# A change to a kernel

A Trainium2 kernel in raw Bass. Each change is traced through the code before it is run; then its result is given, and at the end why.

## The inputs

From the reference program:

~~~python
D_MODEL = 1024
BATCH = 1
SEQ = 256
DEPTH = 1
GRID_W = 64
ATTN_HEADS = 8
HEAD_DIM = 64
ATTN_WIDTH = ATTN_HEADS * HEAD_DIM
WIN_ROWS = 8
WIN_COLS = 16
Q_COLS = 16
BAND_COLS = 2 * WIN_COLS
CONV_WIDTH = D_MODEL - ATTN_WIDTH
CONV_K = 31
IN_WIDTH = 3 * ATTN_WIDTH + 2 * CONV_WIDTH
N_EXPERTS = 16
EC_CAPACITY_FACTOR = 2
EXPERT_FF = 2048
NORM_EPS = 1e-6
CTX_LEN = 256
N_ADA = 6
DIFF_HEADS = 8
DIFF_DH = 64
Q_W = 2 * DIFF_HEADS * DIFF_DH
K_W = 2 * DIFF_HEADS * DIFF_DH
V_W = DIFF_HEADS * 2 * DIFF_DH
ATTN_OUT = V_W
Q_BLK = 128
ROPE_BASE = 10000.0
SGU_CHUNK = 128
SGU_GROUPS = 8
SGU_W = 1024
SGU_GROUP_W = SGU_W // SGU_GROUPS
Z_W = 2 * SGU_W
GATE_W = 2 * D_MODEL
IN_W = Q_W + K_W + V_W + Z_W + GATE_W
PEER_HEADS = 8
PEER_N_KEYS = 128
PEER_N_EXPERTS = PEER_N_KEYS * PEER_N_KEYS
PEER_TOPK = 16
PEER_PK_DIM = 128
PEER_Q_DIM = 2 * PEER_PK_DIM
PEER_BLK = 128
RMS_EPS = 1e-6
_drawn_inputs = setup_inputs
def setup_inputs(seed=0):
    out = dict(first_inputs(seed))
    for name, value in second_inputs(seed + 1).items():
        if name != "x":
            out[name + "_2"] = value
    return out
def setup_inputs(seed=0):
    import zlib
    import numpy as np
    out = dict(_drawn_inputs(seed))
    spreads = {}
    factors = {'rpb': 3.313,
     'conv_ln_g': 3.01,
     'conv_ln_b': 3.164,
     'attn_out_g': 3.298,
     'conv_out_g': 3.202,
     'norm2_g': 4.326,
     'g_pre_mix_2': 6.353,
     'g_post_mix_2': 7.188,
     'g_pre_ffn_2': 2.728,
     'g_post_ffn_2': 8.0,
     'b_gate_2': 8.0,
     'lambda_q1_2': 4.053,
     'lambda_k1_2': 2.784,
     'lambda_q2_2': 8.0,
     'lambda_k2_2': 8.0,
     'subln_g_2': 8.0,
     'sgu_ln_g_2': 8.0,
     'sgu_ln_b_2': 8.0,
     'sgu_b_2': 8.0}
    for name, (base, spread) in spreads.items():
        noise = np.random.default_rng([zlib.crc32(name.encode()), seed]).standard_normal(out[name].shape)
        drawn = base * np.exp(spread * noise) if base else spread * noise
        out[name] = __import__('jax').numpy.asarray(drawn.astype(out[name].dtype))
    for name, factor in factors.items():
        out[name] = (out[name] * factor).astype(out[name].dtype)
    return out
~~~

## The kernel

This version passes the check below. Parts that the changes do not touch are left out, as marked.

~~~python
import concourse.bass as bass
import concourse.mybir as mybir
import numpy as np
F32 = mybir.dt.float32
U32 = mybir.dt.uint32
ALU = mybir.AluOpType
ACT = mybir.ActivationFunctionType
AX = mybir.AxisListType.X
MULT, ADD, SUB, MAX, EQ = ALU.mult, ALU.add, ALU.subtract, ALU.max, ALU.is_equal
NS = 6
SLOT = 4096
NARENA = 25904
# ... lines 13 to 36 left out
    def hit(self, owner, kind, *key, also=(), by=1):
        assert self.owner.setdefault(kind, owner) == owner, kind
        self.n[kind] = self.n.get(kind, 0) + by
        for name in ((kind, *key), *also):
            if self.dry:
                assert name not in self.value, name
                self.value[name] = kind, self.n[kind]
            else:
                assert self.value[name] == (kind, self.n[kind]), name
        return self.sem(kind), by
# ... lines 47 to 49 left out
    def wait_ge(self, *event):
        if event and not self.ev.dry:
            kind, n = self.ev.value[event]
            if self.seen.get(kind, 0) < n:
                self.eng.wait_ge(self.ev.sem(kind), n)
                self.seen[kind] = n
    def hit(self, *event, also=(), by=1):
        return self.ev.hit(self.own, *event, also=also, by=by)
    def step(self, ins):
        self.n += 1
        ins.then_inc(self.ev.sem(self.own), 1)
    def wait_step(self):
        if self.seen.get(self.own, 0) < self.n:
            self.eng.wait_ge(self.ev.sem(self.own), self.n)
            self.seen[self.own] = self.n
# ... lines 65 to 72 left out
        self.of = {}
        self.start()
    def start(self):
        self.ids, self.n, self.last = list(range(8)), 0, {}
# ... lines 77 to 81 left out
        before = self.last.get(b, ())
        self.last[b] = group
        self.of[group] = b
        return b, before
    def at(self, *group):
        return self.of.get(group, 0)
def build(nc, D, out):
    from contextlib import ExitStack
    ctx = ExitStack()
    with ctx:
        PK = ctx.enter_context(nc.sbuf_tensor("PK", [128, NPACK], F32))
        AR = ctx.enter_context(nc.sbuf_tensor("AR", [128, NARENA + NS * SLOT], F32))
        PS = ctx.enter_context(nc.psum_tensor("PS", [128, 8, 512], F32))
        ev = Events(lambda name: ctx.enter_context(nc.semaphore(name)))
        banks = Banks()
# ... lines 97 to 99 left out
        def ar(off, *shape):
            n = 1
            for s in shape:
                n *= s
            t = AR[:, off:off + n]
            if len(shape) == 2:
                return t.rearrange("p (a b) -> p a b", a=shape[0])
            if len(shape) == 3:
                return t.rearrange("p (a b c) -> p a b c", a=shape[0], b=shape[1])
            return t
        ident, ones = pk("ident"), pk("ones")
# ... lines 111 to 116 left out
        X, XN, HT, MOD, SM = ar(0, 2, 1024), ar(2048, 2, 1024), ar(4096, 8, 256), ar(6144, 48, 2), ar(6240, 208)
# ... lines 118 to 123 left out
        ss1, ssc, ssa, ss2, lm, ss3, ss4 = small(2), small(2), small(2), small(2), small(4), small(2), small(2)
        COL = small(64).rearrange("p (q j) -> p q j", q=8)
        lam, ssx, smv, ss2b = small(4), small(2), small(8), small(1)
# ... lines 127 to 136 left out
        TMPR, MX, LS, BIAS = ar(o + 9472, 256), ar(o + 9728, 32), ar(o + 9760, 16), ar(o + 9776, 8, 512)
# ... lines 138 to 140 left out
        LATER, OH = ar(o, 8, 384), ar(o + 4096, 2, 512)
        FIRST = ar(NARENA - 1280, 8, 128)
        XS = [(FIRST if e < 4 else LATER)[:, :, 32 * (e % 4 if e < 4 else e - 4):][:, :, 0:32] for e in range(16)]
        PLACES = [o, o + 5120, 4096]
# ... lines 145 to 152 stand in the diff
        CR, BD, REP, msk = ar(o + 640, 512), ar(SPARE + 4096, 16, 32), ar(o + 1152, 2, 4, 32), ar(o + 1472, 2)
        HCT, CX = ar(o + 1536, 8, 256), ar(o + 3584, 2, 1024)
# ... lines 155 to 161 left out
        BB = BU
        o = W0 + 4096
# ... lines 164 to 170 stand in the diff
        G1, G2, OO, Y2 = ar(o + 10240, 1024), ar(W0, 1024), XN, [ar(o + 8192, 1024), ar(o + 5120, 1024)]
        work = [(a, h) for a in range(2) for h in range(8)]
        Q1 = o + 4096
        QP = [ar(o + 14336, 16, 128), ar(o, 16, 128)]
# ... lines 175 to 184 left out
        PAIRS = ["q", "k", "v", "z0", "z2", "ga", "gs"]
        QX2 = QX.rearrange("p a h t -> p a (h t)")
# ... lines 187 to 192 stand in the diff
        COUNT = {P6: 10, SA: 11, SB: 12, SA0: 6, SA1: 7, S50: 0, S51: 1}
        IN = {}
        def weight(name, n):
            return D[name][n].rearrange("p (j n) -> p j n", j=8)
        def mixer_order():
            todo = []
            def do(text):
# ... lines 200 to 216 stand in the diff
                if 1 <= s <= 8:
# ... lines 218 to 229 stand in the diff
                             + [("cmb", s - 1)] * (9 <= s < 17) + [("exp", s)] * (s < 16) + [("ao", s - 3)] * (s >= 11))
            def steps(*groups):
# ... lines 232 to 250 stand in the diff
                    90: [("back", 1)], 94: [("bke", 1), ("gain2",), ("gain2p",)], 99: [("gain2e",)]}
# ... lines 252 to 256 left out
            for n in range(257):
# ... lines 258 to 275 left out
                if n == 253:
                    todo.append(("part", 1))
            assert not late
# ... lines 279 to 288 stand in the diff
            for dc in range(4):
                pieces = [(m, n, q) for m, q in AHEAD[dc] for n in range(2)]
                total, done = len(pieces), 0
                for b in range(16):
# ... lines 293 to 299 stand in the diff
                        for x in news:
                            todo.append(("pre", pre, *x))
# ... lines 302 to 314 left out
            todo += [("bias",), ("spread", 3, 3), ("biasb",)]
            return todo
        PHASE = expert_order()
# ... lines 318 to 330 stand in the diff
                elif (stage, *x) == ("rt0", 8):
                    new = {o + 16384: ("used", "wq", 0, 1), o + 18432: ("used", "wq", 0, 1), W0 + 2048: ("used", "wq", 3, 0)}
                free.update(new)
# ... lines 334 to 340 left out
        def tensor(pe, w):
            banks.start()
            def turn(by, tag, src, strided, a, *after, second=None):
# ... lines 344 to 654 left out
            def down(dc, i, blk):
# ... lines 656 to 667 left out
                x.then_inc(*w.hit("mm", *key, also=[("used", *key)] + [("mm", "eo", dc, q)] * (blk == 3)))
            def spread(dc, i):
# ... lines 670 to 679 left out
                x.then_inc(*w.hit("mm", "spread", dc, i, also=[("mm", "y", dc)] * (i == 3)))
            def quarter_turn(dc):
                b, before = banks.use("half", dc)
                w.wait_ge(*before)
# ... lines 684 to 690 stand in the diff
                r = PAIRS.index(m)
                for a in range(2):
                    b, before = banks.use("part", m, n, q, a)
# ... lines 694 to 698 left out
                    if a == 0:
                        x.then_inc(*w.hit("mm", "part", m, n, q, a))
# ... lines 701 to 711 left out
                x.then_inc(*w.hit("mm", "part", m, n, q, 1, also=[("used", *key)] if n else ()))
            def bias_pairs():
# ... lines 714 to 717 left out
                pe.matmul(PS[:, b, :], PAIRSUM, BIASB, start=True, stop=True).then_inc(*w.hit("mm", "bias4"))
# ... lines 719 to 734 left out
            def norm_turn(a):
                for tag, j in (("turned", 6), ("moved", 7)):
                    b, before = banks.use(tag, "h3", a)
                    w.wait_ge(*before)
                    w.wait_ge("xn4", a)
                    pe.transpose(PS[:, b, 0:128], XN[:, a, j * 128:(j + 1) * 128], ident).then_inc(*w.hit("mm", tag, "h3", a))
                if a == 0:
                    keep_busy("turn", n=2)
            def rope(x, n, a):
# ... lines 744 to 755 stand in the diff
                for n in range(2):
                    b, before = to[n]
                    w.wait_ge(*before)
                    p = slice(32 * (2 * n + a), 32 * (2 * n + a) + 32)
                    pe.matmul(PS[:, b, :], same32[p, r:r + 1].broadcast_to([32, 128]), BIASB[p, :], start=True, stop=False)
                w.wait_ge("in", *key)
                for event in h2m[a]:
                    w.wait_ge(*event)
# ... lines 764 to 770 stand in the diff
                    w.wait_ge(*before)
                    w.wait_ge("zn", a)
# ... lines 773 to 775 left out
                    x.then_inc(*w.hit("mm", "zmix", a, q))
            def zturn(a):
                turn("copied", "sg", U[:, a, :], False, a, ("zmix", a, 1))
            def bs(n, a):
                tokens(("bs", n, a), ("w_bs", n, a), SGT[a], 0, [("copied", "sg", a, 1)], True)
            def att_scores(ix):
# ... lines 782 to 785 left out
                w.wait_ge("kq", "q", 1, a)
# ... lines 787 to 818 left out
            def ba(n, a):
# ... lines 820 to 909 left out
            mine = {"norm_turn": norm_turn, "rope": rope, "rest": rest, "bs": bs, "zmix": zmix,
# ... lines 911 to 916 left out
        def vector(v, w):
            def rstd1(tag, dst, src, n, eps, *after):
                for event in after:
                    w.wait_ge(*event)
                v.tensor_scalar(dst, src, 1.0 / n, eps, MULT, ADD).then_inc(*w.hit("mean", tag))
            def rstd2(tag, dst):
                w.wait_ge("root", tag)
                v.reciprocal(dst, dst).then_inc(*w.hit("rstd", tag))
# ... lines 925 to 987 left out
                        v.tensor_scalar(AT[:, a, h * 64:(h + 1) * 64], PS[:, banks.at("at", h, 1), a * 64:(a + 1) * 64],
                                        LS[:, 2 * h + a:2 * h + a + 1], None, MULT).then_inc(*w.hit("at", h, a))
# ... lines 990 to 1124 left out
                v.tensor_copy(COL[:, 7, :], MOD[:, 24:32, 0]).then_inc(*w.hit("col"))
# ... lines 1126 to 1160 left out
            w.wait_ge("in", "final_g")
# ... lines 1162 to 1167 left out
            def gathered(dc, i):
# ... lines 1169 to 1172 left out
                v.tensor_copy(EO[:, i % 2, :], PS[:, BH + i % 2, 0:256]).then_inc(*w.hit("eo", dc, QUADS[dc][i]))
# ... lines 1174 to 1176 left out
                v.tensor_tensor(x, x, PS[:, YB[2 + dc % 2], a * 256:(a + 1) * 256], ADD).then_inc(*w.hit("x2", dc, a))
            def gained(dc, a):
# ... lines 1179 to 1185 stand in the diff
                v.tensor_tensor(HT[:, 2 * dc:2 * dc + 2, :], PS[:, banks.at("half", dc), :].rearrange("p (j t) -> p j t", j=2),
                                COL[:, 0, 2 * dc:2 * dc + 2].unsqueeze(2).broadcast_to([128, 2, 256]), MULT).then_inc(*w.hit("half", dc))
# ... lines 1188 to 1194 stand in the diff
            def first_sums():
                for a in range(2):
                    w.wait_ge("sumsq", "x3", 2, a)
                    w.wait_ge("sumsq", "x4", 2, a)
# ... lines 1199 to 1204 left out
            def bias_sum():
                w.wait_ge("mm", "part", LAST_PART[0], 1, LAST_PART[1], 1)
                v.tensor_copy(BIASB, PS[:, BB, :]).then_inc(*w.hit("bsum"))
            def bias_block():
                w.wait_ge("mm", "bias4")
                w.wait_ge("in", "b_gate")
                v.tensor_tensor(BIASB, PS[:, banks.at("bias4"), :], BGT, ADD).then_inc(*w.hit("bsum", 4, also=[("bias4",), ("biasb",)]))
            def both_norms(a):
                s3, s4 = ss3[:, a:a + 1], ss4[:, a:a + 1]
                w.wait_ge("sumsq", "x3", 3, a)
                w.wait_ge("pre8", a)
                w.step(v.scalar_tensor_tensor(s8[:, a:a + 1], s3, 1e-6, s8a[:, a:a + 1], MULT, ADD))
                w.wait_ge("sumsq", "x4", 3, a)
                w.wait_step()
# ... lines 1219 to 1225 stand in the diff
                elif stage == "spread":
# ... lines 1227 to 1242 left out
            both_norms(0)
            gained(3, 1)
# ... lines 1245 to 1276 stand in the diff
                w4 = src.rearrange("p (h q i f) -> p h q i f", h=8, q=2, i=2)
                r4 = RT[:, r, :].rearrange("p (h q i f) -> p h q i f", h=8, q=2, i=2)
# ... lines 1279 to 1281 left out
                w.step(v.tensor_tensor(w4[:, :, :, 1, :], w4[:, :, :, 1, :], sb, MULT))
# ... lines 1283 to 1305 stand in the diff
                    w.wait_ge("mm", "zmix", a, q)
                    for g in range(4 * q, 4 * q + 4):
                        u = U[:, a, g * 128:(g + 1) * 128]
                        i = v.scalar_tensor_tensor(u, PS[:, banks.at("zmix", a, q), (g % 4) * 128:(g % 4 + 1) * 128],
                                                   pk("sgub")[:, g:g + 1], u, ADD, MULT)
                    i.then_inc(*w.hit("zmix", a, q))
            def bs(n, a):
                w.wait_ge("mm", "bs", n, a)
                w.wait_ge("z", "gs", n, a)
                v.tensor_tensor(Y[:, a, n * 512:(n + 1) * 512], TMPG[:, a, n * 512:(n + 1) * 512], PS[:, banks.at("bs", n, a), :],
                                MULT).then_inc(*w.hit("bs", n, a))
            def att_exp(ix):
# ... lines 1318 to 1320 left out
                    w.step(v.tensor_reduce(d[:, q:q + 1], PS[:, banks.at("exp", ix, q), :], AX, MAX))
                    w.wait_step()
                    v.tensor_scalar(d[:, 2 + q:3 + q], d[:, q:q + 1], -0.125, None, MULT).then_inc(*w.hit("dm", ix, q))
            def att_combine(ix):
                ls = LSUM[:, 2 * ix:2 * ix + 2]
                w.wait_ge("exp", ix, 1)
# ... lines 1327 to 1333 left out
                v.scalar_tensor_tensor(AA[:, ix % 2, :], PP[:, ix % 2, 0, :], ls[:, 0:1], TT, MULT, SUB).then_inc(*w.hit("cmb", ix))
            def row_of(tag, col):
                if tag == "g1":
                    w.wait_ge("mm", "bs", 1, 0)
# ... lines 1338 to 1361 left out
                v.tensor_tensor(o3, o3, SSO[:, a * 8:a * 8 + 8].unsqueeze(2).broadcast_to([128, 8, 128]), MULT).then_inc(*w.hit("on", a))
# ... lines 1363 to 1365 left out
            def bae(n, a):
# ... lines 1367 to 1370 left out
                v.tensor_tensor(g, g, PS[:, banks.at("ba", n, a), :], MULT).then_inc(*w.hit("ba", n, a))
# ... lines 1372 to 1374 left out
            def ope(n, a):
# ... lines 1376 to 1380 left out
            def up1(a):
# ... lines 1382 to 1386 left out
            def up2(a):
# ... lines 1388 to 1391 left out
            def fn1(a):
                rstd1(("x5", a), ss6[:, a:a + 1], ss6[:, a:a + 1], 1024, 1e-6, ("sumsq", "x5", a))
            def fn2(a):
# ... lines 1395 to 1465 left out
            def row(ix, k):
                a, h = work[ix]
                off, _ = ROWS[ix, k]
                rows = AR[:, off:off + 1024]
# ... lines 1470 to 1472 left out
            def rt5(ix):
# ... lines 1474 to 1484 left out
                if ix == 15:
                    for k in range(12, 16):
                        v.tensor_scalar(LAST[:, k - 12, :], ident, GT[:, ix, k:k + 1], None, MULT).then_inc(*w.hit("gated_row", k))
            def part(a):
                w.wait_ge("mm", "row", 8 * a + 7, 5 if a else 7)
                for g in (1, 3):
                    v.tensor_copy(PART[:, g, :], PS[:, ACC[a][g], :]).then_inc(*w.hit("part_b", a, g, also=[("part", a, g)]))
            def leave(a):
                w.wait_ge("row", "g2", 1)
                for m in range(2):
                    b = banks.at("leave", a, m)
                    w.wait_ge("sumsq", "out", a, m)
# ... lines 1497 to 1502 left out
                rstd2(("out", a), SMX[:, a, 2:3])
                w.wait_ge("rstd", ("out", a))
                for m in range(2):
# ... lines 1506 to 1512 stand in the diff
                    "norm_turn": norm_turn,
                    "fte": ffn_turn, "qse": query_mean, "rt1": rt1, "rt2": rt2, "rt3": rt3, "rt4": rt4, "row": row, "rt5": rt5, "part": part, "leave": leave}
# ... lines 1515 to 1517 left out
        def scalar(act, w):
            def root(tag, dst):
                w.wait_ge("mean", tag)
                act.activation(dst, dst, ACT.Sqrt).then_inc(*w.hit("root", tag))
            def row_square(tag, a, ss):
                act.activation(XN[:, a, :], X[:, a, :], ACT.Square, accum_out=ss).then_inc(*w.hit("sumsq", tag, a))
            def copied(tag, dst, a):
                for q in range(2):
                    w.wait_ge("mm", "copied", tag, a, q)
                    act.copy(dst[:, 4 * q:4 * q + 4, :], PS[:, banks.at("copied", tag, a, q), :].rearrange("p (j t) -> p j t", j=4)).then_inc(
# ... lines 1528 to 1541 left out
            def softmax(i):
                for h in (2 * i, 2 * i + 1):
                    w.wait_ge("mx", h)
                    for a in range(2):
                        act.activation(S1[:, h % 4, a, :], S1[:, h % 4, a, :], ACT.Exp, bias=MX[:, 16 + 2 * h + a:17 + 2 * h + a],
                                       accum_out=LS[:, 2 * h + a:2 * h + a + 1]).then_inc(*w.hit("soft", h, a))
# ... lines 1548 to 1628 left out
            def context_value(n, a):
                w.wait_ge("mm", "vc", n, a)
                act.copy(VC[:, a, n * 512:(n + 1) * 512], PS[:, banks.at("vc", n, a), :]).then_inc(*w.hit("vc", n, a))
            for e in range(16):
# ... lines 1633 to 1644 left out
                if e < 4:
                    j = 2 * e + 1
                    w.wait_ge("mm", "xsa", j)
                    act.activation(LATER[:, j, :], PS[:, banks.at("xsa", j), 0:384], ACT.Copy, scale=pk("g2")[:, j:j + 1]).then_inc(
                        *w.hit("xsa", j))
                w.wait_ge("mm", "hdt", e)
                act.copy(HDT[e].rearrange("p a b -> p (a b)"), PS[:, BH, :]).then_inc(*w.hit("hdt", e))
                if e == 1:
# ... lines 1653 to 1655 left out
                    for a in range(2):
                        act.activation(CX[:, a, :], IN["ctx",][:, a, :], ACT.Square, accum_out=ssx[:, a:a + 1]).then_inc(
                            *w.hit("sumsq", "cx", a))
                    root("cx", ssx)
            def squares(dc, a):
                f = slice(dc * 256, (dc + 1) * 256)
                s3 = ss3[:, a:a + 1] if dc == 3 else SQ3[:, a, dc:dc + 1]
# ... lines 1663 to 1683 stand in the diff
                        squares(x[0], a)
                        gained_squares(x[0], a)
                elif stage == "piece":
# ... lines 1687 to 1698 left out
            def norm_turn(a):
                w.wait_ge("mm", "moved", "h3", a)
                act.activation(HT[:, 7, a * 128:(a + 1) * 128], PS[:, banks.at("moved", "h3", a), 0:128],
# ... lines 1702 to 1712 stand in the diff
                    if m == "z2":
                        i = act.activation(d, d, ACT.Gelu, accum_out=smv[:, 2 * a + n:2 * a + n + 1])
                    else:
                        i = act.activation(d, d, ACT.Gelu if m == "z0" else ACT.Sigmoid)
                    i.then_inc(*w.hit("z", m, n, a))
# ... lines 1718 to 1729 stand in the diff
            def att_exp(ix):
                for q in range(2):
# ... lines 1732 to 1734 left out
                    act.activation(PP[:, ix % 2, q, :], PS[:, banks.at("exp", ix, q), :], ACT.Exp, bias=DM[:, ix, 2 + q:3 + q], scale=0.125,
                                   accum_out=LSUM[:, 2 * ix + q:2 * ix + q + 1]).then_inc(*w.hit("exp", ix, q))
            def att_combine(ix):
                w.wait_ge("lsl", ix)
                w.wait_ge("exp", ix, 1)
                if ix:
                    w.wait_ge("cmb", ix - 1)
# ... lines 1742 to 1747 stand in the diff
            def att_out(ix):
                a, h = work[ix]
# ... lines 1750 to 1753 left out
                act.activation(PS[:, b, 0:128], PS[:, b, 0:128], ACT.Square, accum_out=SSO[:, a * 8 + h:a * 8 + h + 1]).then_inc(
                    *w.hit("osq", ix))
            def ope(n, a):
                b = banks.at("y2sq", n, a)
                w.wait_ge("y2", n, a)
                act.activation(PS[:, b, :], PS[:, b, :], ACT.Square, accum_out=ssy[:, 2 * a + n:2 * a + n + 1]).then_inc(
                    *w.hit("y2sq", n, a))
            def up2(a):
# ... lines 1762 to 1765 left out
            def qm(h, a):
# ... lines 1767 to 1769 left out
                w.wait_ge("bs", 1, h // 4)
                act.copy(d, PS[:, banks.at("qp", h, a), 0:256].rearrange("p (q t) -> p q t", q=2)).then_inc(*w.hit("qp", h, a))
# ... lines 1772 to 1774 left out
                act.activation(SQP[:, i % 2, :].rearrange("p (q t) -> p q t", q=2), d, ACT.Square).then_inc(*w.hit("qsq", h, a))
            def rt4(ix):
                w.wait_ge("smx", ix)
                act.activation(GT[:, ix, :], BV[:, ix, :], ACT.Exp, bias=SMX[:, ix, 0:1], accum_out=SMX[:, ix, 1:2]).then_inc(
                    *w.hit("gate", ix))
            def back(a):
                for q in range(2):
                    w.wait_ge("mm", "hb", a, q)
                    act.copy(HB[:, a, q * 512:(q + 1) * 512], PS[:, banks.at("hb", a, q), :]).then_inc(*w.hit("hb", a, q))
# ... lines 1784 to 1794 left out
            def last_row(k):
# ... lines 1796 to 1800 left out
                act.activation(LAST[:, k - 12, :], LAST[:, k - 12, :], ACT.Copy, scale=one).then_inc(*w.hit("last", k))
            def part(a):
                w.wait_ge("mm", "row", 8 * a + 7, 5 if a else 7)
                for g in (0, 2):
                    act.copy(PART[:, g, :], PS[:, ACC[a][g], :]).then_inc(*w.hit("part_a", a, g, also=[("part", a, g)]))
            def leave(a):
# ... lines 1807 to 1809 left out
                for m in range(2):
                    w.wait_ge("mm", "leave", a, m)
# ... lines 1812 to 1818 stand in the diff
                    "fte": ffn_turn, "qme": qm, "qse": lambda h, a: root(("q", 8 * a + h), RQ[:, a, 2 * h:2 * h + 2]), "rt4": rt4, "bke": back, "act": weights, "last": last_row, "part": part, "leave": leave}
            for stage, *x in ORDER:
                if stage in mine:
                    mine[stage](*x)
        def gpsimd(pool, w):
# ... lines 1824 to 1842 left out
            def row(ix, k):
                off, free = ROWS[ix, k]
                w.wait_ge("ei", ix)
                w.wait_ge(*free)
# ... lines 1847 to 1852 left out
        def sync(sp, w):
            user, turn, ids = {}, [0], [list(range(NS))]
# ... lines 1855 to 1875 left out
            first = iter((5, 2, 3, 1, 0, 4, 5, 2, 0, 3, 4, 5, 1, 2, 3, 4, 5, 0, 1, 2, 3, 4, 5, 0, 1))
# ... lines 1877 to 1931 left out
            for stage, *x in PHASE:
                if stage == "pre":
                    early(*x)
                elif stage == "down":
                    if x == [0, 1, 1]:
                        w.wait_ge("mm", "upw", 15, 3)
                    elif x == [0, 1, 2]:
                        load(NS + 2, ("final_g",), D["final_g"].partition_broadcast(128), 1024)
                        sp.dma_start(BGT, D["b_gate_2"]).then_inc(*w.hit("bgate", also=[("in", "b_gate")], by=16))
                    elif x == [1, 0, 0]:
                        user[S50] = user[S51] = user[5]
# ... lines 1943 to 1953 stand in the diff
                    square(("w_bs", *x), "w_branch_sgu_2", x[0])
                elif stage == "take" and x[0] == 0:
# ... lines 1956 to 2089 left out
~~~

## The check

Each version is built for the chip and then run in the instruction-level simulator with its race detector on. The run must end, and the outputs must be finite and agree with the reference within bounds. A version can fail by a data race, a semaphore race, a deadlock, NaN or inf, wrong values, a read of memory that it has not written, or a refusal by the build. The simulator fills memory that was never written with NaN and refuses most reads of bytes that still belong to an earlier tile.

## Change 1, to the kernel above

~~~diff
--- before.py
+++ after.py
@@ -145,8 +145,8 @@
         SG, HID = ar(o + 6144, 512), ar(o + 6656, 512)
         GEQ, SHZ, BGT = ar(3072, 4, 256), ar(2048, 6, 63), ar(2432, 512)
         HDT = [ar(o + (16384, 18432, 12288, 14336)[e // 4] + e % 4 * 512, 4, 128) for e in range(16)]
-        JUNK, BIASB, EO = ar(o + 20480, 2, 256), ar(o + 20992, 512), ar(o + 22528, 2, 256)
-        XG = ar(o, 2, 1024)
+        BIASB, EO = ar(o + 20992, 512), ar(o + 22528, 2, 256)
+        XG3, GAP = ar(o + 20480, 2, 256), ar(o, 2, 1024)
         o += 7680
         SPARE = o + 1536
         LG, AFT, TV, TI, TF = ar(o, 2, 16), ar(o + 32, 2, 256), ar(o + 544, 32), ar(o + 576, 32).bitcast(U32), ar(o + 608, 32)
@@ -164,7 +164,7 @@
         KX, VX, QX, Y = ar(o, 8, 256), ar(o + 2048, 2, 1024), ar(o + 4096, 2, 8, 128), ar(o + 6144, 2, 1024)
         U, VV, GA = ar(o + 8192, 2, 1024), ar(o + 10240, 2, 1024), ar(o + 12288, 2, 1024)
         SGT = [ar(o + 10240, 8, 128), ar(o + 11264, 8, 128)]
-        RT, TMPG = ar(3072, 2, 512), ar(o + 14336, 2, 1024)
+        RT, TMPG = ar(2048, 4, 512), ar(o + 14336, 2, 1024)
         PP, TT, AA, ATT = ar(o + 16384, 2, 2, 512), ar(o + 18432, 512), ar(o + 18944, 2, 512), ar(o + 19968, 2, 512)
         DM, PAIRSUM, OYT = pk("wr").rearrange("p (x d) -> p x d", x=16), pk("wr"), HT
         DG = {"g1": ar(o + 4096, 8, 128), "g2": ar(o + 5120, 8, 128)}
@@ -187,6 +187,8 @@
         INTO = {"q": QX2, "k": Y, "v": VX, "z0": U, "z2": VV, "ga": GA, "gs": TMPG}
         def part_of(m, a, n):
             return INTO[m][:, a, n * 512:(n + 1) * 512]
+        def first_part_of(m, a, n):
+            return GAP[:, a, n * 512:(n + 1) * 512] if m == "ga" else part_of(m, a, n)
         P6, SA, SB, SA0, SA1, S50, S51 = range(15, 22)
         place = [NARENA + i * SLOT for i in range(NS)] + [W0, SPARE, o + 21504, o + 14336, o, o + 16384, *PLACES]
         place += [2048, o + 8192, o + 2048, o + 8192, o + 10240, NARENA + 5 * SLOT, NARENA + 5 * SLOT + 2048]
@@ -200,17 +202,11 @@
                 for word in text.split():
                     stage, *x = word.split(".")
                     todo.append((stage, *(int(i) if i.isdigit() else i for i in x)))
-            do("norm_turn.0 rest.k.0 norm_turn.1 x3 rest.k.1 turned.k.0.0 turned.k.1.0 rest.q.0 rope.k.0.0 rope.k.1.0 turned.k.0.1 turned.k.1.1")
-            do("rest.v.0 rope.k.0.1 rope.k.1.1 turned.q.0.0 turned.q.1.0 rest.v.1 rope.q.0.0 rope.q.1.0 rest.q.1 turned.q.0.1 turned.q.1.1")
-            do("rest.z2.0 rope.q.0.1 rope.q.1.1")
-            first = [("rest", "z2", 1), ("zn1",), ("rest", "z0", 0), ("zn2",), ("zn3",), ("rest", "ga", 0), ("zmix", 0), ("rest", "gs", 0),
-                     ("zturn", 0), ("bs", 0, 0), ("bs", 1, 0)]
-            then = [("rest", "z0", 1), ("zmix", 1), ("rest", "ga", 1), ("zturn", 1), ("rest", "gs", 1), ("bs", 0, 1), ("bs", 1, 1)]
-            def filler(fill):
-                while fill:
-                    todo.append(fill.pop(0))
-                    if todo[-1][0] in ("rest", "bs"):
-                        return
+            do("norm_turn.0 rest.k.0 norm_turn.1 x3_root ga turned.k.0.0 turned.k.1.0 rest.k.1 turned.k.0.1 turned.k.1.1 rest.q.0 rope.k.0.0 rope.k.1.0")
+            do("turned.q.0.0 turned.q.1.0 rest.z2.0 rope.k.0.1 rope.k.1.1 bend.z2.0 rest.z0.0 rope.q.0.0 rope.q.1.0 zn1.0 bend.z0.0 rest.ga.0 zn2.0 zn3.0")
+            do("bend.ga.0 rest.gs.0 bend.gs.0")
+            fill = ["rest.v.0", "rest.v.1", "x3", "zmix.0", "zturn.0 rest.q.1 turned.q.0.1 turned.q.1.1", "rest.z2.1", "rope.q.0.1 rope.q.1.1 rest.z0.1", "",
+                    "bs.0.0", "bs.1.0"]
             for s in range(10):
                 if s < 8:
                     todo.append(("sc", s))
@@ -218,12 +214,11 @@
                     todo.append(("cmb", s - 1))
                 if s < 8:
                     todo.append(("exp", s))
-                filler(first)
+                do(fill[s])
                 if 1 <= s <= 8:
                     todo.append(("trn", s - 1))
                 if s >= 2:
                     todo += [("av", s - 2), ("ao", s - 2)]
-            assert not first
             pairs = []
             for s in range(8, 19):
                 pairs.append([("sc", s)] * (s < 16) + [("trn", s - 2)] * (10 <= s < 18) + [("av", s - 3)] * (s >= 11)
@@ -232,19 +227,17 @@
                 for x in groups:
                     todo.extend(x)
             steps([("hn1", 0), ("hn2", 0)], pairs[0])
-            filler(then)
-            steps(pairs[1], [("ht", 0), ("hte", 0), ("gain1",)], pairs[2], [("ba", 0, 0), ("bae", 0, 0), ("gain1p",), ("gain1e",)], pairs[3])
-            steps([("ba", 1, 0), ("bae", 1, 0)], pairs[4])
-            filler(then)
-            steps([("yt", 0), ("yte", 0)], pairs[5], [("op", 0, 0), ("ope", 0, 0)], pairs[6], [("op", 1, 0), ("ope", 1, 0)], pairs[7])
-            filler(then)
-            steps([("up1", 0), ("up2", 0)], pairs[8], [("fn1", 0), ("fn2", 0)], pairs[9], [("ft", 0), ("fte", 0)], pairs[10])
+            do("rest.ga.1")
+            steps(pairs[1], [("ht", 0), ("hte", 0), ("gain1",)], pairs[2], [("ba", 0, 0), ("bae", 0, 0), ("gain1p",), ("gain1e",)])
+            do("bend.z2.1 bend.z0.1")
+            steps(pairs[3], [("ba", 1, 0), ("bae", 1, 0), ("zn1", 1)], pairs[4], [("yt", 0), ("yte", 0), ("zn2", 1), ("zn3", 1)])
+            steps(pairs[5], [("op", 0, 0), ("ope", 0, 0)], pairs[6], [("op", 1, 0), ("ope", 1, 0), ("zmix", 1)], pairs[7])
+            do("rest.gs.1")
+            steps([("up1", 0), ("up2", 0)], [("zturn", 1)], pairs[8], [("fn1", 0), ("fn2", 0)], pairs[9], [("ft", 0), ("fte", 0)], pairs[10])
             todo += [("take", 0), ("qm", 0, 0), ("qme", 0, 0), ("rt0", 0), ("qs", 0, 0), ("qm", 1, 0), ("rt1", 0), ("rt2", 0), ("qse", 0, 0),
                      ("qme", 1, 0), ("qs", 1, 0), ("back", 0), ("bke", 0), ("rt3", 0), ("rt4", 0), ("rt5", 0),
                      ("qse", 1, 0)]
-            filler(then)
-            filler(then)
-            assert not then
+            do("bend.gs.1 bend.ga.1 bs.0.1 bs.1.1")
             late = {12: [("hn1", 1)], 14: [("hn2", 1), ("ht", 1)], 18: [("hte", 1)], 22: [("ba", 0, 1)], 25: [("bae", 0, 1)],
                     26: [("ba", 1, 1)], 29: [("bae", 1, 1)], 30: [("yt", 1)], 32: [("yte", 1)], 34: [("op", 0, 1)], 38: [("ope", 0, 1), ("op", 1, 1)],
                     42: [("ope", 1, 1)], 44: [("up1", 1)], 46: [("up2", 1)], 48: [("fn1", 1)], 50: [("fn2", 1), ("ft", 1)], 54: [("fte", 1)],
@@ -279,10 +272,10 @@
             return todo
         ORDER = mixer_order()
         HEADS = [tuple(x) for stage, *x in ORDER if stage == "qm"]
-        RING = [5, 2, 3, 4]
+        RING = [3, 4, 5, 2]
         QUADS = [[0, 1, 2, 3]] * 3 + [[2, 3, 0, 1]]
-        AHEAD = [[]] + [[(m, q) for m in ("k", "q", "v", "z2", "z0")] for q in range(3)]
-        AHEAD[3] += [(m, q) for m in ("ga", "gs") for q in range(3)]
+        AHEAD = [[]] + [[(m, q) for m in PAIRS[:6]] for q in range(3)]
+        AHEAD[3] += [("gs", q) for q in range(3)]
         FIRST_PART, LAST_PART = AHEAD[1][0], AHEAD[3][-1]
         def expert_order():
             todo, pre = [], 0
@@ -293,7 +286,7 @@
                     if dc < 3:
                         upto = total * (b - 2) // 13 if b > 2 else 0
                     else:
-                        upto = (10 * (b - 2) // 5 if b < 8 else 10 + 12 * (b - 7) // 8) if b > 2 else 0
+                        upto = (9 * (b - 2) // 5 if b < 8 else 9 + 9 * (b - 7) // 8) if b > 2 else 0
                     here = pieces[done:upto]
                     news = [(m, q) for m, n, q in here if n == 0]
                     if dc < 3:
@@ -318,13 +311,15 @@
         ROWS = {}
         def row_places():
             halves = [[NARENA + i * SLOT, NARENA + i * SLOT + 2048] for i in RING]
-            free = {o + 21504: ("zn", 1)}
+            free = {}
             for i, event in ((2, ("wq", 0, 0)), (0, ("w_bs", 0, 1)), (1, ("w_bs", 1, 1))):
                 free.update({k: ("used", *event) for k in halves[i]})
             bufs = list(free)
             for stage, *x in ORDER:
                 new = {}
-                if (stage, *x) == ("yt", 1):
+                if (stage, *x) == ("bs", 1, 1):
+                    new[o + 21504] = ("zn", 1)
+                elif (stage, *x) == ("yt", 1):
                     new[o + 2048] = ("used", "w_ba", 1, 1)
                 elif (stage, *x) == ("qme", 3, 1):
                     new = {k: ("used", "wq", 1, 0) for k in halves[3]}
@@ -684,7 +679,7 @@
                 for a in range(2):
                     w.wait_ge("xg", dc, a)
                     for j in (2 * dc, 2 * dc + 1):
-                        x = pe.transpose(PS[:, b, (j % 2 * 2 + a) * 128:(j % 2 * 2 + a + 1) * 128], XG[:, a, j * 128:(j + 1) * 128], ident)
+                        x = pe.transpose(PS[:, b, (j % 2 * 2 + a) * 128:(j % 2 * 2 + a + 1) * 128], X[:, a, j * 128:(j + 1) * 128], ident)
                 x.then_inc(*w.hit("mm", "half", dc))
             def piece(m, n, q):
                 key = ("pre", m, q)
@@ -744,12 +739,12 @@
                 b, before = banks.use("kq", x, n, a)
                 w.wait_ge(*before)
                 w.wait_ge("rope", x, n, a)
-                r = a
+                r = 2 * n + a
                 for j in range(4):
                     i = pe.transpose(PS[:, b, j * 128:(j + 1) * 128], RT[:, r, j * 128:(j + 1) * 128], ident)
                 i.then_inc(*w.hit("mm", "kq", x, n, a))
             def rest(m, a):
-                key = ("w_in2", m, a if m in ("z0", "ga", "gs") else 0)
+                key = ("w_in2", m, 0 if m in ("k", "v") else a)
                 to = [banks.use("joined", m, n, a) for n in range(2)]
                 r = PAIRS.index(m)
                 w.wait_ge("biasb")
@@ -764,7 +759,7 @@
                 for n in range(2):
                     for j in (6, 7):
                         x = pe.matmul(PS[:, to[n][0], :], HT[:, j, a * 128:(a + 1) * 128], IN[key][:, n, j - 6, :], start=False, stop=(j == 7))
-                    x.then_inc(*w.hit("mm", "rest", m, n, a, also=[("used", *key)] if n and (a or m in ("z0", "ga", "gs")) else ()))
+                    x.then_inc(*w.hit("mm", "rest", m, n, a, also=[("used", *key)] if n and (a or m not in ("k", "v")) else ()))
             def zmix(a):
                 for q in range(2):
                     b, before = banks.use("zmix", a, q)
@@ -1179,7 +1174,9 @@
                 f = slice(dc * 256, (dc + 1) * 256)
                 w.wait_ge("in", "final_g")
                 w.wait_ge("x2", dc, a)
-                v.tensor_tensor(XG[:, a, f], X[:, a, f], IN["final_g",][:, f], MULT).then_inc(
+                if dc < 3:
+                    w.wait_ge("sumsq", "x3", dc, a)
+                v.tensor_tensor(XG3[:, a, :] if dc == 3 else X[:, a, f], X[:, a, f], IN["final_g",][:, f], MULT).then_inc(
                     *w.hit("xg", dc, a, also=[("used", "final_g")] if dc == 3 and a else ()))
             def quarter_turn(dc):
                 w.wait_ge("mm", "half", dc)
@@ -1188,7 +1185,7 @@
             def piece(m, n, q):
                 if q:
                     for a in range(2):
-                        d = part_of(m, a, n)
+                        d = first_part_of(m, a, n)
                         w.wait_ge("mm", "part", m, n, q, a)
                         w.wait_ge("part", m, n, q - 1, a)
                         v.tensor_tensor(d, d, PS[:, banks.at("part", m, n, q, a), :], ADD).then_inc(*w.hit("summed", m, n, q, a, also=[("part", m, n, q, a)]))
@@ -1219,7 +1216,7 @@
                 v.tensor_tensor(s4, s4, s8[:, a:a + 1], ADD).then_inc(*w.hit("mean", ("x4", a)))
                 rstd2(("x4", a), s4)
                 w.wait_ge("rstd", ("x4", a))
-                v.tensor_scalar(XN[:, a, 768:1024], XG[:, a, 768:1024], s4, None, MULT).then_inc(*w.hit("xn4", a))
+                v.tensor_scalar(XN[:, a, 768:1024], XG3[:, a, :], s4, None, MULT).then_inc(*w.hit("xn4", a))
             for stage, *x in PHASE:
                 if stage == "bias":
                     bias_sum()
@@ -1245,32 +1242,34 @@
             def norm_turn(a):
                 d = HT[:, 6, a * 128:(a + 1) * 128]
                 w.wait_ge("mm", "turned", "h3", a)
-                w.wait_ge("col")
+                w.wait_ge("sumsq", "x3", 3, 1)
                 v.tensor_scalar(d, PS[:, banks.at("turned", "h3", a), 0:128], COL[:, 0, 6:7], COL[:, 5, 6:7], MULT, ADD).then_inc(
                     *w.hit("turned", "h3", a))
                 if a == 0:
                     both_norms(1)
-            def x3():
+            def x3_root():
                 w.step(v.tensor_tensor(ss3, ss3, ss3a, ADD))
                 w.wait_step()
                 rstd1("x3", ss3, ss3, 1, 1e-6)
                 rstd2("x3", ss3)
+            def x3():
                 w.wait_ge("rstd", "x3")
                 for i in range(2):
-                    v.tensor_scalar(X[:, i, :], XG[:, i, :], ss3[:, i:i + 1], None, MULT).then_inc(*w.hit("x3", i))
+                    w.step(v.tensor_scalar(X[:, i, 0:768], X[:, i, 0:768], ss3[:, i:i + 1], None, MULT))
+                    v.tensor_scalar(X[:, i, 768:1024], XG3[:, i, :], ss3[:, i:i + 1], None, MULT).then_inc(*w.hit("x3", i))
             def rest(m, a):
                 for n in range(2):
                     d = part_of(m, a, n)
                     w.wait_ge("mm", "rest", m, n, a)
-                    w.wait_ge("part", m, n, 2, a)
+                    w.wait_ge(*(("ga", a) if m == "ga" else ("part", m, n, 2, a)))
                     v.scalar_tensor_tensor(d, d, ss4[:, a:a + 1], PS[:, banks.at("joined", m, n, a), :], MULT, ADD).then_inc(
                         *w.hit("joined", m, n, a))
             def rope(x, n, a):
-                r = a
+                r = 2 * n + a
                 src = part_of(x, a, n)
                 w.wait_ge("joined", x, n, a)
-                if (x, n) != ("k", 0):
-                    w.wait_ge("mm", "kq", *{("k", 1): ("k", 0), ("q", 0): ("k", 1), ("q", 1): ("q", 0)}[x, n], a)
+                if x == "q":
+                    w.wait_ge("mm", "kq", "k", n, a)
                 w.wait_ge("mm", "moved", "h3", 1)
                 w.step(v.tensor_tensor(RT[:, r, :].rearrange("p (h d) -> p h d", h=8), src.rearrange("p (h d) -> p h d", h=8),
                                        cos[:, a, :].unsqueeze(1).broadcast_to([128, 8, 64]), MULT))
@@ -1283,23 +1282,21 @@
                 w.wait_step()
                 w.step(v.tensor_tensor(r4[:, :, :, 1, :], r4[:, :, :, 1, :], w4[:, :, :, 0, :], ADD))
                 v.tensor_tensor(r4[:, :, :, 0, :], r4[:, :, :, 0, :], w4[:, :, :, 1, :], SUB).then_inc(*w.hit("rope", x, n, a))
-            def zn1():
-                for a in range(2):
-                    m = smv[:, 2 * a:2 * a + 1]
-                    w.wait_ge("z", "z2", 1, a)
-                    w.step(v.tensor_scalar(m, m, smv[:, 2 * a + 1:2 * a + 2], 1.0 / 1024, ADD, MULT))
-                    w.wait_step()
-                    v.tensor_scalar(VV[:, a, :], VV[:, a, :], m, None, SUB).then_inc(*w.hit("zc", a))
-            def zn2():
-                rstd1("zv", smv[:, 4:6], smv[:, 4:6], 1024, 1e-5, ("sumsq", "zv", 1))
-                rstd2("zv", smv[:, 4:6])
-            def zn3():
-                w.wait_ge("rstd", "zv")
+            def zn1(a):
+                m = smv[:, 2 * a:2 * a + 1]
+                w.wait_ge("z", "z2", 1, a)
+                w.step(v.tensor_scalar(m, m, smv[:, 2 * a + 1:2 * a + 2], 1.0 / 1024, ADD, MULT))
+                w.wait_step()
+                v.tensor_scalar(VV[:, a, :], VV[:, a, :], m, None, SUB).then_inc(*w.hit("zc", a))
+            def zn2(a):
+                rstd1(("zv", a), smv[:, 4 + a:5 + a], smv[:, 4 + a:5 + a], 1024, 1e-5, ("sumsq", "zv", a))
+            def zn3(a):
+                rstd2(("zv", a), smv[:, 4 + a:5 + a])
+                w.wait_ge("rstd", ("zv", a))
                 w.wait_ge("in", "rows")
-                for a in range(2):
-                    w.step(v.scalar_tensor_tensor(VV[:, a, :], VV[:, a, :], smv[:, 4 + a:5 + a], IN["rows",][:, 0, :], MULT, MULT))
-                    w.wait_step()
-                    v.tensor_tensor(VV[:, a, :], VV[:, a, :], IN["rows",][:, 1, :], ADD).then_inc(*w.hit("zn", a))
+                w.step(v.scalar_tensor_tensor(VV[:, a, :], VV[:, a, :], smv[:, 4 + a:5 + a], IN["rows",][:, 0, :], MULT, MULT))
+                w.wait_step()
+                v.tensor_tensor(VV[:, a, :], VV[:, a, :], IN["rows",][:, 1, :], ADD).then_inc(*w.hit("zn", a))
             def zmix(a):
                 w.wait_ge("z", "z0", 1, a)
                 for q in range(2):
@@ -1506,7 +1503,7 @@
                     d = OUTS[a][:, m * 512:(m + 1) * 512]
                     w.wait_ge("leave", a, m)
                     v.scalar_tensor_tensor(d, d, SMX[:, a, 2:3], X[:, a, m * 512:(m + 1) * 512], MULT, ADD).then_inc(*w.hit("out", a, m))
-            mine = {"x3": x3, "rest": rest, "turned": rope, "zn1": zn1, "zn2": zn2, "zn3": zn3, "zmix": zmix, "bs": bs, "exp": att_exp,
+            mine = {"x3_root": x3_root, "x3": x3, "rest": rest, "turned": rope, "zn1": zn1, "zn2": zn2, "zn3": zn3, "zmix": zmix, "bs": bs, "exp": att_exp,
                     "cmb": att_combine, "gain1": lambda: row_of("g1", COL[:, 3, :]), "gain2": lambda: row_of("g2", COL[:, 4, :]),
                     "gain1e": lambda: row_copied("g1", G1), "gain2e": lambda: row_copied("g2", G2),
                     "hn1": hn1, "hn2": hn2, "hte": heads_turn, "bae": bae, "ope": ope, "up1": up1, "up2": up2, "fn1": fn1, "fn2": fn2,
@@ -1663,21 +1660,21 @@
                 w.wait_ge("x2", dc, a)
                 if dc + a:
                     w.wait_ge("sumsq", "x3", *((dc, 0) if a else (dc - 1, 1)))
-                act.activation(JUNK[:, 0, :], X[:, a, f], ACT.Square, scale=1.0 / 32, accum_out=s3).then_inc(*w.hit("sumsq", "x3", dc, a))
+                act.activation(HT[:, 6, :], X[:, a, f], ACT.Square, scale=1.0 / 32, accum_out=s3).then_inc(*w.hit("sumsq", "x3", dc, a))
             def gained_squares(dc, a):
                 f = slice(dc * 256, (dc + 1) * 256)
                 s4 = ss4[:, a:a + 1] if dc == 3 else SQ4[:, a, dc:dc + 1]
                 w.wait_ge("xg", dc, a)
                 if dc + a:
                     w.wait_ge("sumsq", "x4", *((dc, 0) if a else (dc - 1, 1)))
-                act.activation(JUNK[:, 1, :], XG[:, a, f], ACT.Square, scale=1.0 / 32, accum_out=s4).then_inc(*w.hit("sumsq", "x4", dc, a))
+                act.activation(ar(2048, 256) if (dc, a) == (3, 1) else HT[:, 7, :], XG3[:, a, :] if dc == 3 else X[:, a, f], ACT.Square, scale=1.0 / 32, accum_out=s4).then_inc(*w.hit("sumsq", "x4", dc, a))
                 if dc == 3:
                     root(("x4", a), s4)
             def piece(m, n, q):
                 if q == 0:
                     for a in range(2):
                         w.wait_ge("mm", "part", m, n, q, a)
-                        act.copy(part_of(m, a, n), PS[:, banks.at("part", m, n, q, a), :]).then_inc(*w.hit("part", m, n, q, a))
+                        act.copy(first_part_of(m, a, n), PS[:, banks.at("part", m, n, q, a), :]).then_inc(*w.hit("part", m, n, q, a))
             for stage, *x in PHASE:
                 if stage == "spread" and x[1] == 3 and x[0] < 3:
                     for a in range(2):
@@ -1702,11 +1699,11 @@
                                ACT.Identity, scale=COL[:, 0, 7:8], bias=COL[:, 5, 7:8]).then_inc(*w.hit("moved", "h3", a))
                 if a == 0:
                     gained_squares(3, 1)
-                else:
-                    root("x3", ss3)
-            def rest(m, a):
-                if m in ("q", "k", "v"):
-                    return
+            def gate_moved():
+                for a in range(2):
+                    w.wait_ge("part", "ga", 1, 2, a)
+                    act.copy(GA[:, a, :], GAP[:, a, :]).then_inc(*w.hit("ga", a))
+            def bend(m, a):
                 for n in range(2):
                     d = part_of(m, a, n)
                     w.wait_ge("joined", m, n, a)
@@ -1718,12 +1715,11 @@
             def rope(x, n, a):
                 dst = KX[:, 4 * n:4 * n + 4, a * 128:(a + 1) * 128] if x == "k" else QX[:, a, 4 * n:4 * n + 4, :]
                 w.wait_ge("mm", "kq", x, n, a)
-                w.wait_ge("x3", 1)
+                w.wait_ge("ga", 1)
                 act.copy(dst, PS[:, banks.at("kq", x, n, a), :].rearrange("p (j t) -> p j t", j=4)).then_inc(*w.hit("kq", x, n, a))
-            def zn1():
-                for a in range(2):
-                    w.wait_ge("zc", a)
-                    act.activation(Y[:, a, :], VV[:, a, :], ACT.Square, accum_out=smv[:, 4 + a:5 + a]).then_inc(*w.hit("sumsq", "zv", a))
+            def zn1(a):
+                w.wait_ge("zc", a)
+                act.activation(Y[:, a, :], VV[:, a, :], ACT.Square, accum_out=smv[:, 4 + a:5 + a]).then_inc(*w.hit("sumsq", "zv", a))
             def zturn(a):
                 w.wait_ge("mm", "zmix", a, 1)
                 copied("sg", SGT[a], a)
@@ -1742,6 +1738,8 @@
                 act.activation(TT, PP[:, ix % 2, 1, :], ACT.Copy, scale=LSUM[:, 2 * ix + 1:2 * ix + 2]).then_inc(*w.hit("tt", ix))
             def att_turn(ix):
                 w.wait_ge("mm", "att", ix)
+                if ix == 1:
+                    w.wait_ge("x3", 1)
                 if ix > 1:
                     w.wait_ge("mm", "av", ix - 2)
                 act.copy(ATT[:, ix % 2, :], PS[:, banks.at("att", ix), :]).then_inc(*w.hit("att", ix))
@@ -1812,7 +1810,8 @@
                     act.activation(QP[a][:, 4 * m:4 * m + 4, :].rearrange("p a t -> p (a t)"), PS[:, banks.at("leave", a, m), :], ACT.Square,
                                    accum_out=SMX[:, a, 2 + m:3 + m]).then_inc(*w.hit("sumsq", "out", a, m))
                 root(("out", a), SMX[:, a, 2:3])
-            mine = {"norm_turn": norm_turn, "rest": rest, "rope": rope, "zn1": zn1, "zn2": lambda: root("zv", smv[:, 4:6]), "zturn": zturn,
+            mine = {"norm_turn": norm_turn, "x3_root": lambda: root("x3", ss3), "ga": gate_moved, "bend": bend, "rope": rope, "zn1": zn1,
+                    "zn2": lambda a: root(("zv", a), smv[:, 4 + a:5 + a]), "zturn": zturn,
                     "exp": att_exp, "cmb": att_combine, "trn": att_turn, "ao": att_out,
                     "hn1": lambda a: root(("on", a), SSO[:, a * 8:a * 8 + 8]), "yte": lambda a: copied("yt", OYT[:, :, a * 128:(a + 1) * 128], a), "ope": ope,
                     "up1": lambda a: root(("y2", a), ss5[:, a:a + 1]), "up2": up2, "fn1": lambda a: root(("x5", a), ss6[:, a:a + 1]),
@@ -1943,11 +1942,11 @@
                         ids[0], turn[0] = [2, 3, 4], 0
                     down(*x)
             user[5] = user[S50]
-            turn[0], ids[0] = 0, RING
+            turn[0], ids[0] = 2, RING
             for stage, *x in ORDER:
-                if stage == "rest" and (x[1] == 0 or x[0] in ("z0", "ga", "gs")):
+                if stage == "rest" and (x[1] == 0 or x[0] not in ("k", "v")):
                     ring(("w_in2", x[0], x[1]), D["w_in_2"][PAIRS.index(x[0]), 3].rearrange("p (n j c) -> p n j c", n=2, j=2), 2, 2, 512)
-                elif stage == "zn1":
+                elif stage == "zn1" and x[0] == 0:
                     w.wait_ge("mm", "y", 3)
                     load(NS + 2, ("rows",), D["rows"].partition_broadcast(128), 2, 1024)
                 elif stage == "bs" and x[1] == 0:
~~~

### Trace

1. Hunks in order.
- Names: `JUNK` and `XG` go; `XG3` takes o+20480..20992 and `GAP` takes o..o+2048.
- `RT` grows to four rows at 2048..4096.
- `first_part_of` sends "ga" to `GAP`.
- `mixer_order`: q and z work is split per half a; `x3_root`, `ga` and `bend` are new; `filler` is replaced by `fill` strings.
- `RING` becomes [3,4,5,2]; `AHEAD` carries ga from dc 1; the dc 3 pace is 9+9.
- `row_places`: o+21504 becomes free at ("bs",1,1).
- Tensor: `quarter_turn` reads X; rope uses r=2n+a; w_in2 keys for q and z2 are per a.
- Vector: `gained` is in place for dc<3; `both_norms`, `norm_turn`, `x3`, `rest`, `rope` and `zn1..3` change.
- Scalar: squares put their discard in HT 6/7 or ar(2048,256); `gate_moved`, `bend`, `att_turn` change.
- Sync: `turn[0]=2`; loads per a; rows are loaded at zn1.0.

2. In-place X. Does `gained` overwrite X before the scalar engine squares it? For dc<3 it waits `("sumsq","x3",dc,a)`, and `squares` waits `x2`. `gained_squares` and the transpose of j=2dc, 2dc+1 run behind `xg`. For dc 3 the product goes to `XG3`, and X[768:] stays whole for `squares(3,a)`. `x3` later scales X[0:768]; vector has by then passed `mm half` 0..2 in its `quarter_turn` and `sumsq x4 3 1` in `both_norms(1)`. Every reader is finished. The new wait gives no visible cycle: `squares(dc,a)` needs only `x2` and an earlier sumsq.

3. Discards in HT 6 and 7. The quarter turns fill HT rows 0..5, and pieces up to q=2 read the quarters those turns produce. Real HT 6 data comes from vector `norm_turn(0)`, now behind `sumsq x3 3 1`, the last discard in row 6. Row 7 on the scalar engine: `gained_squares(3,0)` precedes `both_norms(0)` → `xn4` → `moved` → the copy, so it is ordered. `gained_squares(3,1)` follows row 7's first real write, and its discard therefore goes to 2048..2304.

4. Is the dropped `wait_ge("col")` needed? COL is written by vector earlier. Vector now waits `mm turned h3 0`, which tensor issues after `xn4`, a later vector result. The chain covers COL.

5. 2048..2304 against others. BGT starts at 2432, and XN's live tail for a=0 is 2816..3072. RT[0] is written after vector passed `sumsq x4 3 1`. RT[1] is 2560..3072 and RT[3] is 3584..4096, both over XN tails; `rope` waits `mm moved h3 1`, after all four XN transposes. This closes.

6. RT against OO = XN. Head h of a=0 occupies 2048+128h. Heads 4..7 cover RT[1]. "turned.q.0.1" writes RT[1] at s=5; tensor reads it and scalar empties the bank at s=6 in `fill[6]`, while the `ao` entries at s=5 and s=6 are heads 3 and 4. At s=6 the scalar rope entry waits `mm kq q 0 1` before `ao 4`. The OO write itself is in left-out lines; the printed stage table puts `ao` on scalar, after that wait. RT[0] was read before `sc 0`, while `ao 0` comes at s=2. RT[3] covers a=1 heads 4..7, from ix 12. RT reuse by q is held by `mm kq k n a`.

7. `GAP`. Its first write is ga q=0 in dc 1. q=1 and q=2 each wait the previous part. The total for dc 3 is 9 pairs, 18 pieces: upto at b=3 is 1, b=7 is 9, b=8 is 10, b=11 is 13, b=15 is 18, so everything is issued. In dc 1 it is 12·13//13 = 12. `gate_moved` waits `part ga 1 2 a`, whose count also covers n=0. Destination GA at o+12288 was HDT 8..11, the first quad of dc 3 (b 0..3); ga q=2 pieces are indices 10 and 11, at b=9 and 10. TMPG overlays HDT 12..15, blocks 4..7; gs begins at index 12, b=11. KX covers `GAP`, and scalar rope waits `("ga",1)`. Vector `rest("ga")` waits `("ga",a)`. All are ordered.

8. `XG3` against attention. ATT[1] is o+20480..20992, exactly `XG3`. `att_turn(1)` waits `("x3",1)`; vector runs x3 at s=2 after cmb 1 and exp 2, so that wait is met. ATT[0], AA, TT and PP end at or below o+20480. BIASB at o+20992 is untouched.

9. v arrives late: rest.v.0 at s=0, rest.v.1 at s=1. Can `av 0` at s=2 read VX[:,1] early? cmb 0 precedes rest.v.1 on vector, so trn 0 alone proves nothing. At s=2 the order is trn 1, then av 0; trn 1 consumes AA of cmb 1, which vector issues after rest.v.1. The tensor wait line is left out, yet AA must be waited for. The chain holds.

10. Split z norm. zn1(0) on scalar discards into Y[:,0], the k part; vector finished both turned.k.*.0 before `zc 0`. For a=1 the discard hits Y[:,1], with turned.k.*.1 done long before and bs.*.1 later; Y[:,0] then holds a=0 results and is not touched. Tags ("zv",a) match across mean, root and rstd. zn3's rstd2 waits root, then its own rstd. SGT[0] covers VV[:,0] only and is written after `mm zmix 0 1`; VV[:,1] survives. G1 (o+10240..11264) comes after bs.*.0, and Y2[0] over U[:,0] comes after zturn.0.

11. HT reuse: the yt.0 copy writes tokens 0..127, while rest.gs.1 reads 128..255. All a=0 rests are finished by s=0.

12. Ring. Turns: k 2, q0 3, z2.0 4, z0.0 5, ga.0 6, gs.0 7, v 8, q1 9, z2.1 10, z0.1 11, bs 12 and 13, ga.1 14. If ba and op take one each, these are 15..18, gs.1 is 19, and the next w_bs pair is 20, 21, with wq 22. Modulo 4 these give 0, 1, 2, the indices in `row_places`. The same count on the old order gives 16, 17, 18, so the shift of four agrees; the ring calls for ba, op and take are left out. k still takes slot 5 first. The `row_places` body that admits o+21504 is partly left out, but its event `("zn",1)` exists and comes earlier in ORDER.

13. Scalar order: bend.z2.0, rope.q, zn1.0, bend.z0.0, and vector's rest.z2.0, rest.z0.0, zn1.0, rest.ga.0. Each wait points to the same or an earlier stage in ORDER. bend.z0.1 precedes zmix 1, and bend.gs.1 precedes bs.0.1. No cycle is found.

14. Weighing: no fault follows from printed lines. Remaining doubt lies in unseen bank rotation and weight placement of the reordered pieces. The riskiest new access is RT[1] over OO heads 4..7, closed by scalar's `w.wait_ge("mm", "kq", x, n, a)` at s=6 ahead of `ao 4`. The forecast is a pass.

Verdict before the run: it passes the check (chance of passing: 76 in 100).

### Result

The version passed the check. It also gave the right result on a Trainium2 chip.

## Why change 1 passed

A near version failed with a data race:

~~~text
RaceCondition: Single-core race (core 0)
READ(AR) without proper synchronization with prior op WRITE(AR) that updates s_slot8 to 32, but this READ only waited on s_slot8 >= 16. The prior op is SDMA packets on HWDGE queue of SP (qSPDynamicHW) engines 0,1,2,3,4,5,6,7,8,9,10,11,12,13,14,15 (#249 on engine 0).
Prior Instruction I-510 :  SP DMACopy wait:S[s_xg]>=8 out=[dt.float32@AR_set+32048:[[50480, 128], [1, 2048]]] in=[dt.float32@in_rows_set:[[0, 128], [1, 2048]]] queue=qSPDynamicHW mode=Copy oob_is_err=True cce_op=AluOpType.bypass single_packet=False ant_dge_precooked=True  update:S[s_slot8]+=16
[cut]
~~~

From that version to this one (the hunks that bear on the fault; one other is left out):

~~~diff
--- before.py
+++ after.py
@@ -146,6 +146,6 @@
         GEQ, SHZ, BGT = ar(3072, 4, 256), ar(2048, 6, 63), ar(2432, 512)
         HDT = [ar(o + (16384, 18432, 12288, 14336)[e // 4] + e % 4 * 512, 4, 128) for e in range(16)]
-        JUNK, BIASB, EO = ar(o + 20480, 2, 256), ar(o + 20992, 512), ar(o + 22528, 2, 256)
-        XG3, GAP = ar(o + 23040, 2, 256), ar(o, 2, 1024)
+        BIASB, EO = ar(o + 20992, 512), ar(o + 22528, 2, 256)
+        XG3, GAP = ar(o + 20480, 2, 256), ar(o, 2, 1024)
         o += 7680
         SPARE = o + 1536
@@ -1243,5 +1243,5 @@
                 d = HT[:, 6, a * 128:(a + 1) * 128]
                 w.wait_ge("mm", "turned", "h3", a)
-                w.wait_ge("col")
+                w.wait_ge("sumsq", "x3", 3, 1)
                 v.tensor_scalar(d, PS[:, banks.at("turned", "h3", a), 0:128], COL[:, 0, 6:7], COL[:, 5, 6:7], MULT, ADD).then_inc(
                     *w.hit("turned", "h3", a))
@@ -1661,5 +1661,5 @@
                 if dc + a:
                     w.wait_ge("sumsq", "x3", *((dc, 0) if a else (dc - 1, 1)))
-                act.activation(JUNK[:, 0, :], X[:, a, f], ACT.Square, scale=1.0 / 32, accum_out=s3).then_inc(*w.hit("sumsq", "x3", dc, a))
+                act.activation(HT[:, 6, :], X[:, a, f], ACT.Square, scale=1.0 / 32, accum_out=s3).then_inc(*w.hit("sumsq", "x3", dc, a))
             def gained_squares(dc, a):
                 f = slice(dc * 256, (dc + 1) * 256)
@@ -1668,5 +1668,5 @@
                 if dc + a:
                     w.wait_ge("sumsq", "x4", *((dc, 0) if a else (dc - 1, 1)))
-                act.activation(JUNK[:, 1, :], XG3[:, a, :] if dc == 3 else X[:, a, f], ACT.Square, scale=1.0 / 32, accum_out=s4).then_inc(*w.hit("sumsq", "x4", dc, a))
+                act.activation(ar(2048, 256) if (dc, a) == (3, 1) else HT[:, 7, :], XG3[:, a, :] if dc == 3 else X[:, a, f], ACT.Square, scale=1.0 / 32, accum_out=s4).then_inc(*w.hit("sumsq", "x4", dc, a))
                 if dc == 3:
                     root(("x4", a), s4)
@@ -1738,4 +1739,6 @@
             def att_turn(ix):
                 w.wait_ge("mm", "att", ix)
+                if ix == 1:
+                    w.wait_ge("x3", 1)
                 if ix > 1:
                     w.wait_ge("mm", "av", ix - 2)
~~~

The delicate point is where `XG3` lives. It holds the gained last quarter of X until `x3` and `both_norms` have read it. The near version put it at `ar(o + 23040, 2, 256)`.

Slot `NS + 2` is `o + 21504`, and sync loads `rows` (2048 values) there, up to o+23552, over all of that `XG3`. The message shows this load: `in_rows_set`, 2048 wide at AR+32048, updating `s_slot8`. The load itself waits for `s_xg`>=8, and sync's `w.wait_ge("mm", "y", 3)` stands before it. The first proves the last `gained` product was written, and neither proves that it was read. The racing READ had waited for `s_slot8`>=16, the earlier `final_g` load. It is likely one of the `XG3` reads; the message does not name its instruction.

The rule comes from the code and the message: a buffer's last reads must be ordered before a DMA reuses its bytes.

Now `XG3, GAP = ar(o + 20480, 2, 256), ar(o, 2, 1024)` ends at o+20992, below the slot. This takes the old `JUNK` bytes, so the squares' discards move to HT rows 6 and 7 and ar(2048,256), and vector's `norm_turn` waits `("sumsq", "x3", 3, 1)`. The new place is also ATT[1], so `att_turn(1)` waits `w.wait_ge("x3", 1)`.

Both `o` are taken as 10544: 32048 − 21504 gives the later one, and the earlier one's setting is left out.

The trace in hindsight. The forecast was right. Step 8 came nearest the deciding point: it placed `XG3` on ATT[1] and closed that with `("x3",1)`. It did not test `XG3` against the `rows` load in o+21504..23552, the neighbour that broke the near version; the new range ends 512 values below it.

Step 6 is false in '"turned.q.0.1" writes RT[1] at s=5': that text is `fill[4]`, so s=4. Its conclusion stands, since the rope copies are in `fill[6]`, before `ao 4`.

Step 12 rested on assumed ring calls for ba, op and take, step 9 on a left-out tensor wait, and step 6 on a left-out OO write. The pass settles the doubts about bank rotation and weight placement for this version.

To carry over. When a change moves a buffer that must outlive a phase, compare its full range with every slot that a DMA loads in that lifetime, and check that the load's wait covers the buffer's last read and not only its last write.
